# A change to a kernel

A Trainium2 kernel in raw Bass. Each change is traced through the code before it is run; then its result is given, and at the end why.

## The inputs

From the reference program:

~~~python
D_MODEL = 1024
BATCH = 1
SEQ = 2048
DEPTH = 1
F32 = jnp.float32
EPS = 1e-6
N_MEM = 256
D_MIX = D_MODEL
D_A = D_MIX // 4
D_B = D_MIX // 4
D_C = D_MIX // 4
D_D = D_MIX - D_A - D_B - D_C
HG_HEADS = 4
HG_DK = D_A // HG_HEADS
HG_DV = D_A // HG_HEADS
HG_CHUNK = 64
LRU_BLOCKS = 4
LRU_BW = D_B // LRU_BLOCKS
LRU_CONV = 4
LRU_C = 8.0
S5_GROUP = 16
S5_GROUPS = D_C // S5_GROUP
S5_STATE = 64
RW_HEADS = 4
RW_HD = D_D // RW_HEADS
RW_DECAY_LORA = 32
RW_A_LORA = 32
RW_G_LORA = 64
RW_LN_EPS = 64e-5
P_D = 3 * D_D + RW_DECAY_LORA + RW_A_LORA + RW_G_LORA
XA_HEADS = 4
XA_HD = D_MODEL // XA_HEADS
D_FF = 2816
FFN_CONV = 3
IN_SIZES = (D_A, D_A, D_A, D_A, D_B, D_B, D_C, P_D)
P_IN = sum(IN_SIZES)
IN_SPLITS = tuple(int(v) for v in np.cumsum(IN_SIZES)[:-1])
RW_SPLITS = tuple(int(v) for v in np.cumsum((D_D, D_D, D_D, RW_DECAY_LORA, RW_A_LORA, RW_G_LORA))[:-1])
kernel_name = 'hymba_style_hgrn2_rglru_s5_rwkv7_hybrid'
~~~

## The kernel

This version passes the check below. Parts that the changes do not touch are left out, as marked.

~~~python
from contextlib import ExitStack
import concourse.bass as bass
import numpy as np
from concourse import mybir
F32 = mybir.dt.float32
F32R = mybir.dt.float32r
I32 = mybir.dt.int32
ALU = mybir.AluOpType
ACT = mybir.ActivationFunctionType
AX_X = mybir.AxisListType.X
P = 128
SEQ, D_MODEL, N_MEM = 2048, 1024, 256
KT = D_MODEL // P
G2 = 2
TB = 512
NB = SEQ // TB
TC = 128
NCH = SEQ // TC
CB = TB // TC
# ... lines 20 to 34 left out
SCAN = ("q", "k", "cum", "r", "kp", "kk", "b", "csig")
LATE = ("ag", "dg", "bonus", "yb", "yc")
class Signal:
    def __init__(self, sem, n=1, unit=1, seed=0):
        self.sem, self.n, self.unit, self.seed = sem, n, unit, seed
    def at(self, p, k=None, back=0):
        k = self.n if k is None else k + 1
        return self.sem, p * (self.n * self.unit) + ((self.seed - back) * self.n + k) * self.unit
    def seed_by(self, engine):
        engine.sem_inc(self.sem, self.seed * self.n * self.unit)
class Own:
    def __init__(self, engine, sem, p=0, n=0):
        self.engine, self.sem, self.p, self.n, self.k = engine, sem, p, n, 0
    def done(self, instruction, signal=None, k=0):
        if signal is None:
            instruction.then_inc(self.sem, 1)
            self.k += 1
            self.engine.wait_ge(self.sem, self.p * self.n + self.k)
        else:
            instruction.then_inc(signal.sem, 1)
# ... lines 55 to 60 stand in the diff
    def sem(name):
        return ctx.enter_context(nc.semaphore(name))
    n_prm = D["prm"].shape[1]
    prm = sb("prm_sb", [P, n_prm])
    cst = sb("cst", [P, 3 * P + TB])
    derived = sb("derived", [P, 8 * G2])
    masks = mixers.enter_context(nc.sbuf_tensor("masks_sb", [P, 2 * P + len(LEVELS) * HD], F32))
    lora = mixers.enter_context(nc.sbuf_tensor("lora_sb", [P, 6, P], F32))
    lru_w = mixers.enter_context(nc.sbuf_tensor("lru_w_sb", [P, 4, P], F32))
    C = {"prm": prm, "ident": cst[:, 0:P], "headones": cst[:, P:2 * P], "ones": cst[:, 2 * P:3 * P], "reset": cst[:, 3 * P:],
         "pair_mask": masks[:, 0:2 * P].rearrange("p (m n) -> p m n", m=2),
         "level_mask": masks[:, 2 * P:].rearrange("p (m n) -> p m n", n=HD),
         "lora": lora, "lru_w": lru_w, "loaded": sem("constants_loaded"), "loaded_n": 3 * 16,
         "first_loaded": sem("constants_first"), "first_loaded_n": 2 * 16,
         "prepared": sem("constants_prepared")}
# ... lines 76 to 96 left out
        own.done(act.activation(d[5], d[5], ACT.Exp, scale=-1.0))
        own.done(act.activation(d[5], d[5], ACT.Ln, bias=1.0))
# ... lines 99 to 114 left out
SCAN_INPUTS = (("feats", (len(SCAN) - 1, G2, TC)), ("cs", (G2, 1 + TC)), ("va", (G2 * P,)), ("vd", (G2 * P,)))
SCAN_IN = max(2 * sum(int(np.prod(shape)) for _, shape in SCAN_INPUTS), KT * TB + D_MODEL)
def scan_inputs(nc, ctx):
    I = {"space": ctx.enter_context(nc.sbuf_tensor("scan_in", [P, SCAN_IN], F32))}
    at = 0
    for u in range(2):
        for name, shape in SCAN_INPUTS:
            size = int(np.prod(shape))
            x = I["space"][:, at:at + size]
# ... lines 124 to 126 left out
            I[name, u] = x
            at += size
    for u in range(2):
        I["loaded", u] = Signal(nc.alloc_semaphore(f"loaded{u}"), 2, 16)
        I["v_loaded", u] = Signal(nc.alloc_semaphore(f"v_loaded{u}"), 2, 16)
    return I
def load_chunk(sp, D, I, n, u):
    at = bass.ds(n, 1)
    for dst, src in ((I["feats", u], D["scan"][at, :, 0:len(SCAN) - 1]), (I["cs", u][:, :, 1:], D["scan"][at, :, len(SCAN) - 1])):
        names = " ".join("bcd"[:len(src.shape) - 2])
        sp.dma_start(dst, src.rearrange(f"a p {names} -> (a p) {names}")).then_inc(I["loaded", u].sem, 16)
def load_values(sp, D, I, n, u):
# ... lines 139 to 145 stand in the diff
        def bank(name, shape):
            return mem.enter_context(nc.psum_tensor(name, shape, F32))
        def sig(name, n=1, unit=1, seed=0):
            return Signal(nc.alloc_semaphore(name), n, unit, seed)
        WR = 3
        w_ring = sb("w_ring", [P, WR, D_MODEL])
        w_high, w_low = (sb("w_" + n, [P, WR, D_MODEL], F32R) for n in ("high", "low"))
        x_turned = I["space"][:, 0:KT * TB].rearrange("p (k n) -> p k n", k=KT)
        x_tok = I["space"][:, KT * TB:KT * TB + D_MODEL]
# ... lines 155 to 191 left out
        z_mixed, lat_act, k_sq, ss_root, rk_ready = (sig("z_mixed", Z_TILES), sig("lat_act"), sig("k_sq", G2),
                                                     sig("ss_root"), sig("rk_ready", G2))
        conv_done, a_ready, th_ready, om_ready, om_root = (sig("conv_done", 1, 1, 1), sig("a_ready", G2),
                                                           sig("th_ready", G2), sig("om_ready", G2), sig("om_root", G2))
        csig_done = sig("csig_done", G2)
        f_clamped, f_log, lb_log = sig("f_clamped"), sig("f_log"), sig("lb_log")
# ... lines 198 to 206 stand in the diff
        block = mem.enter_context(nc.Block())
        def blocks(run):
            for p in range(NB):
                run(p, p < NB - 1)
        def x_tile(p, j):
            return x_tok if p else first_tok[j]
        @block.sync
        def _(sp):
# ... lines 215 to 230 left out
            def features(p, name, ts=range(G2)):
                part, names = ("scan", SCAN) if name in SCAN else ("late", LATE)
                src = T["h" if name == "yb" else name]
                for t in ts:
                    sp.dma_start(D[part][bass.ds(p * CB, CB), :, names.index(name), t].rearrange("c p n -> p c n"),
                                 src[:, t].rearrange("p (c n) -> p c n", c=CB)).then_inc(stored.sem, 16)
            def tokens(p, name):
                src = {"va": tok[:, :, 0:G2 * P], "cu": tok[:, :, G2 * P:], "vd": v_tok[:]}[name]
                sp.dma_start(D[name][bass.ds(p * CB, CB)].rearrange("c p n -> p c n"), src).then_inc(stored.sem, 16)
# ... lines 240 to 301 left out
            def run(p, has_next, has_before=True):
                for n in range(WR, NF + (WR if has_next else 0)):
# ... lines 304 to 309 left out
                    if not has_next and n == 9:
                        sp.wait_ge(*wide_ready.at(p))
                        sp.wait_ge(*hn_ready.at(p))
                        sp.wait_ge(*stored.at(0))
                        sp.wait_ge(*r_stored.at(0))
                        for u in range(2):
                            load_chunk(sp, D, I, u, u)
                            load_values(sp, D, I, u, u)
# ... lines 318 to 327 left out
                    if n == 9:
                        sp.wait_ge(*z_mixed.at(p, 4))
                        sp.sem_inc(s1_hold, 1)
                        for t in range(G2):
                            out = D["scan"][bass.ds(p * CB, CB), :, SCAN.index("r"), t].rearrange("c p n -> p c n")
                            sp.dma_start(out, z[:, 3 + t, 1:].rearrange("p (c n) -> p c n", c=CB)).then_inc(r_stored.sem, 16)
            r_stored.seed_by(sp)
            stored.seed_by(sp)
# ... lines 336 to 343 stand in the diff
                for n in range(NF):
                    pool.wait_ge(*w_high_ready.at(p, n))
                    pool.tensor_tensor(w_low[:, n % WR], w_ring[:, n % WR], w_high[:, n % WR], ALU.subtract).then_inc(w_split.sem, 1)
            blocks(run)
        @block.tensor
        def _(pe):
# ... lines 350 to 456 left out
        def _(act):
# ... lines 458 to 479 left out
            def run(p, has_next):
# ... lines 481 to 508 left out
                for n in range(Z_TILES):
                    if n == 3:
                        act.wait_ge(*r_stored.at(p, back=1))
# ... lines 512 to 527 left out
                act.wait_ge(*stored.at(p, back=1))
# ... lines 529 to 597 left out
        def _(dve):
# ... lines 599 to 623 left out
            def run(p, has_next):
                own = Own(dve, dve_own, p, 59)
                for n in range(Z_TILES):
                    if n == 3:
                        dve.wait_ge(*r_stored.at(p, back=1))
# ... lines 629 to 646 left out
                dve.wait_ge(*stored.at(p, back=1))
# ... lines 648 to 735 left out
def s5_buffers(nc, ctx):
    def sb(name, shape):
        return ctx.enter_context(nc.sbuf_tensor(name, shape, F32))
    NG, GC, L = S5_GROUPS, S5_WIDTH, S5_BLOCK
    S = {n: sb("s5_" + n, shape) for n, shape in (
        ("raw", [P, 3, NG]), ("sign", [P, 2]), ("b_in", [P, 2, NG, GC]), ("c_in", [P, 2, NG, GC]), ("d_skip", [P, NG]),
        ("re", [P, L + 1, NG]), ("im", [P, L + 1, NG]), ("sre", [P, L + 1, NG]), ("sim", [P, L + 1, NG]), ("simb", [P, L + 1, NG]),
        ("b_bar", [P, 2, NG, GC]), ("b_pad", [P, NG, 3, GC]), ("c_pad", [P, NG, 2 * L, GC]), ("w_p", [P, NG, L, GC]),
        ("step_pow", [P, 2, 2, NG]), ("coef", [P, S5_STEPS, NG, 2]), ("corner", [P, P]), ("tmp", [P, NG, GC]), ("u_sub", [P, 2, L * NG * GC]), ("u_grouped", [P, 2, L * NG * GC]))}
# ... lines 745 to 824 left out
    tt, tmp, c_in, row = dve.tensor_tensor, S5["tmp"], S5["c_in"], S5["c_pad"][:, :, S5_BLOCK - 1 + n]
    me.done(tt(tmp[:], c_in[:, 1], s5_wide(S5["sim"][:, n]), ALU.mult))
    me.done(tt(row, c_in[:, 0], s5_wide(S5["sre"][:, n]), ALU.mult))
    me.done(tt(row, row, tmp[:], ALU.add))
def s5_input_row(dve, me, S5, n):
    tt, tmp, b_bar, row = dve.tensor_tensor, S5["tmp"], S5["b_bar"], S5["w_p"][:, :, S5_BLOCK - 1 - n]
# ... lines 831 to 837 stand in the diff
        def bank(name, shape):
            return mem.enter_context(nc.psum_tensor(name, shape, F32))
        def sig(name, n=1, unit=1, seed=0):
            return Signal(nc.alloc_semaphore(name), n, unit, seed)
        H = G2 * 2
        NL = len(LEVELS)
        NI = NL - 2
        MID = TC // 2 - 1
        feats, cs, va, vd = ([I[name, u] for u in range(2)] for name in ("feats", "cs", "va", "vd"))
# ... lines 847 to 874 left out
        oy = [sb(f"oy{u}", [P, 2, G2, TC]) for u in range(2)]
# ... lines 876 to 881 left out
        Q, K, CUM, R, KP, KK, B = range(len(SCAN) - 1)
        BR, KPK, KPR = range(3)
        loaded, v_loaded = ([I[name, u] for u in range(2)] for name in ("loaded", "v_loaded"))
# ... lines 885 to 891 left out
        y_done, w_ready, x_done = sig("y_done", 2 * NI), sig("w_ready", 2 * NI), sig("x_done", 2 * NI)
        x_out, inv_out = sig("x_out", 2 * (NI - 1)), sig("inv_out")
        cy_done, cy_out, cx_done, cx_out = sig("cy_done"), sig("cy_out"), sig("cx_done"), sig("cx_out", 1, 1, 1)
        turned_k, tok_out = sig("turned_k"), sig("tok_out", 1, 1, 1)
        pairs_a, scored_a, raw_used = sig("pairs_a", 2), sig("scored_a", 2), sig("raw_used")
        diag_out = sig("diag_out", 1, 1, 1)
# ... lines 898 to 904 stand in the diff
        block = mem.enter_context(nc.Block())
        LAST = NCH - 1
        def rows(q):
            return slice(q * HD, (q + 1) * HD)
        def slot(q, t):
            return q * G2 + t
# ... lines 911 to 914 left out
        def iterations(run):
            run(-1, -1, 1, 3, False)
            for i in range(NCH):
                run(i, i // 2, i % 2, min(3, LAST - i), True)
        @block.sync
        def _(sp):
            for s in stored:
                s.seed_by(sp)
            def run(i, k, u, steps, has_b):
                if steps > 0 and i > 0:
                    sp.wait_ge(*out_done.at(i + 1, back=2))
                    load_values(sp, D, I, i + 1, 1 - u)
                if steps > 2:
                    sp.wait_ge(*raw_used.at(i + 1))
                    load_chunk(sp, D, I, i + 3, 1 - u)
                if has_b:
                    sp.wait_ge(*oy_out.at(i))
                    sp.dma_start(D["oy"][bass.ds(i, 1)].rearrange("a p k t n -> (a p) k t n"), oy[u][:]).then_inc(stored[u].sem, 16)
            for name in ("raw", "sign"):
# ... lines 934 to 944 stand in the diff
            def sides(x, b):
                x = x.rearrange("p t (g h b) -> p t g h b", h=2, b=b)
                return x[:, :, :, 0], x[:, :, :, 1]
            def prepare(p, k, u):
                pool.wait_ge(*loaded[u].at(k))
                q, kk, cum = feats[u][:, Q], feats[u][:, K], feats[u][:, CUM]
# ... lines 951 to 985 left out
        def _(act):
# ... lines 987 to 1012 left out
            def run(i, k, u, steps, has_b):
# ... lines 1014 to 1026 left out
                for level in range(NI - 1):
# ... lines 1028 to 1038 left out
                    if level == 1 and has_b:
                        act.wait_ge(*out_done.at(i))
                        act.wait_ge(*stored[u].at(k, back=1))
                        act.activation(oy[u][:].rearrange("p k t n -> p (k t n)"), ps_t[:, 0], ACT.Copy).then_inc(oy_out.sem, 1)
# ... lines 1043 to 1083 left out
        def _(dve):
# ... lines 1085 to 1143 left out
            def run(i, k, u, steps, has_b):
# ... lines 1145 to 1189 left out
                elif i == NCH - 1:
# ... lines 1191 to 1428 left out
KV_IN_S5, KV_IN_MIX, KV_RING = 5, 6, 6
def memory_buffers(nc):
    top = nc.sbuf_top // 32 * 32 - MEM_KEPT
    M = {"base": top}
    for name, shape in (("mn", [P, KT, N_MEM]), ("ring", [P, KV_RING, D_MODEL]), ("kv", [P, 2 * KT, N_MEM])):
        M[name] = nc.alloc_sbuf_tensor_at("mem_" + name, shape, F32, offset=top)
        top += 4 * int(np.prod(shape[1:]))
    return M
def key_or_value(pe, M, n, out, loaded):
    pe.wait_ge(*loaded)
# ... lines 1439 to 1445 stand in the diff
        def sig(name, n=1, unit=1, seed=0):
            return Signal(nc.alloc_semaphore(name), n, unit, seed)
        NG, NP, GC, L = S5_GROUPS, S5_STATE, S5_WIDTH, S5_BLOCK
        NS = SEQ // L
        HALF = NS // 2
        PASSES5 = S5_STEPS + 1
# ... lines 1452 to 1455 left out
        gate = I["space"][:, 0:GATE].rearrange("p (t n) -> p t n", t=G2)
        w_glu = I["space"][:, GATE:GATE + GLU].rearrange("p (k t n) -> p k t n", k=G2, t=G2)
# ... lines 1458 to 1465 left out
        yt = sb("yt", [P, G2, SEQ])
# ... lines 1467 to 1473 left out
        for space, parts in ((gate[:].rearrange("p t n -> p (t n)"), 2), (yt[:].rearrange("p t n -> p (t n)"), 2), (inv[:], 1),
                             (S5["u_grouped"][:, 0], 1)):
            step += [space[:, m * NG * P:(m + 1) * NG * P].rearrange("p (g n) -> p g n", g=NG) for m in range(parts)]
        assert DEAD_BEFORE_KEPT <= M["base"] and nc.sbuf_base <= M["base"] + 4 * (KT * N_MEM + KV_RING * D_MODEL)
# ... lines 1478 to 1486 left out
        wt_done, wt_out = sig("wt_done", 4), sig("wt_out", 4)
        v_done, v_out = sig("v_done", NBANK), sig("v_out", NBANK)
        m_ready, m_ready_act = sig("m_ready", S5_STEPS - ON_ACT), sig("m_ready_act", ON_ACT)
        l_done, l_out = sig("l_done", PASSES5 * NBANK), sig("l_out", PASSES5 * NBANK)
        y_done, y_out = sig("y_done5", NBANK), sig("y_out5", NBANK)
        yt_done, yt_out = sig("yt_done", NBANK), sig("yt_out", NBANK)
# ... lines 1493 to 1501 stand in the diff
        block = mem.enter_context(nc.Block())
        @block.sync
        def _(sp):
            sp.dma_start(w_glu[:], D["s5_glu"]).then_inc(loaded.sem, 16)
            def load_kv(n):
                sp.dma_start(M["ring"][:, n % KV_RING], D["wkv"][n]).then_inc(kv_in[n % KV_RING].sem, 16)
            sp.wait_ge(*y_done.at(0))
            sp.wait_ge(*l_out.at(0))
            sp.dma_start(m_t, D["mem"].rearrange("(j p) n -> p j n", p=P)).then_inc(m_in.sem, 16)
            for n in range(KV_RING):
                load_kv(n)
            for b in range(NB):
                sp.wait_ge(*yc_ready.at(0, b))
                if b >= 2:
                    sp.wait_ge(*kv_done.at(0, b - 2))
# ... lines 1517 to 1526 stand in the diff
                act.wait_ge(*u_turned.at(0, n))
                act.activation(u_g[:, 2 * n:2 * n + 2].rearrange("p g n -> p (g n)"), ps[:, n], ACT.Copy).then_inc(u_out.sem, 1)
            for n in range(4):
                act.wait_ge(*wt_done.at(0, n))
                act.activation(w_in[:, 4 * n:4 * n + 4].rearrange("p g n -> p (g n)"), ps[:, 4 + n], ACT.Copy).then_inc(wt_out.sem, 1)
            for n in range(NBANK):
# ... lines 1533 to 1546 left out
            act.wait_ge(*m_in.at(0))
# ... lines 1548 to 1557 left out
            for n in range(NBANK):
                t, b = n // NB, n % NB
                act.wait_ge(*glu_done.at(0, n))
                act.activation(gate[:, t, b * TB:(b + 1) * TB], ps[:, n], ACT.Sigmoid, bias=col("s5_b_glu", t)).then_inc(glu_out.sem, 1)
            for b in range(NB):
                for t in range(G2):
                    act.wait_ge(*o_ready.at(0, t * NB + b))
                    act.activation(sq[:, t, b * TB:(b + 1) * TB], yt[:, t, b * TB:(b + 1) * TB], ACT.Square).then_inc(sq_ready.sem, 1)
            for b in range(NB):
                act.wait_ge(*n_out.at(0, b))
                act.activation(inv[:, b * TB:(b + 1) * TB], inv[:, b * TB:(b + 1) * TB], ACT.Sqrt).then_inc(n_root.sem, 1)
                if b < 2:
                    for k in range(4 * b, 4 * b + 4):
                        act.wait_ge(*m_turned.at(0, k // 2))
                        act.activation(M["mn"][:, k], ps[:, 4 + k // 2, k % 2 * N_MEM:(k % 2 + 1) * N_MEM], ACT.Copy,
                                       scale=col("xa_mem_norm", k)).then_inc(mn_ready.sem, 1)
            for n in range(KV_IN_S5):
                act.wait_ge(*kv_done.at(0, n))
                act.activation(M["kv"][:, n], ps[:, 4 + n % 4, 0:N_MEM], ACT.Copy).then_inc(kv_out.sem, 1)
        @block.vector
        def _(dve):
            me = Own(dve, own_v)
            tt, ts, stt = dve.tensor_tensor, dve.tensor_scalar, dve.scalar_tensor_tensor
            ADD, MUL = ALU.add, ALU.mult
            dve.memset(h[:, :, 0, HALF:], 0.0)
            def make_step(n):
                tt(step[n].rearrange("p g (a m) -> p g a m", a=2),
                   S5["corner"][:].rearrange("p (b a m) -> p b a m", a=2, b=1).broadcast_to([P, NG, 2, NP]),
                   S5["coef"][:, n].rearrange("p g (a b) -> p g a b", b=1).broadcast_to([P, NG, 2, NP]), MUL).then_inc(m_ready.sem, 1)
            for n in range(2):
                make_step(n)
            for n in range(4):
                dve.wait_ge(*t_done.at(0, n))
                for g in range(4 * n, 4 * n + 4):
                    last = stt(taps[:, g], ident, d_skip[:, g:g + 1], ps[:, n, g % 4 * P:(g % 4 + 1) * P], MUL, ADD)
                last.then_inc(t_out.sem, 1)
            for n in range(2, S5_STEPS - ON_ACT):
                make_step(n)
            for n in range(PASSES5):
# ... lines 1597 to 1602 left out
            for n in range(NBANK):
                half, t, j = n // 4, n // 2 % 2, n % 2 * 4
                dve.wait_ge(*yt_done.at(0, n))
                to = yt[:, t].rearrange("p (s h l) -> p h l s", h=2, l=L)[:, half, j:j + 4]
# ... lines 1607 to 1611 left out
            for n in range(NBANK):
                t, b = n // NB, n % NB
# ... lines 1614 to 1616 left out
                tt(yt[:, t, at], yt[:, t, at], gate[:, t, at], MUL).then_inc(o_ready.sem, 1)
            for b in range(NB):
# ... lines 1619 to 1621 left out
            for b in range(NB):
# ... lines 1623 to 1626 left out
                for t in range(G2):
                    last = stt(yt[:, t, at], yt[:, t, at], col("s5_norm", t), inv[:, at], MUL, MUL)
                last.then_inc(yc_ready.sem, 1)
        @block.tensor
        def _(pe):
# ... lines 1632 to 1691 left out
            for n in range(NBANK):
                t, b = n // NB, n % NB
                pe.wait_ge(*yt_out.at(0))
                pe.wait_ge(*loaded.at(0))
                for k in range(G2):
                    mm = pe.matmul(ps[:, n], w_glu[:, k, t], yt[:, k, b * TB:(b + 1) * TB], start=k == 0, stop=k == G2 - 1)
# ... lines 1698 to 1706 left out
            for b in range(NB):
                pe.wait_ge(*glu_out.at(0, b))
                pe.wait_ge(*sq_ready.at(0, G2 * b + 1))
                for k in range(G2):
                    mm = pe.matmul(ps[:, b], ones, sq[:, k, b * TB:(b + 1) * TB], start=k == 0, stop=k == G2 - 1)
                mm.then_inc(n_done.sem, 1)
            pe.wait_ge(*mn_ready.at(0))
            for n in range(KV_IN_S5):
                if n >= 4:
# ... lines 1716 to 1722 stand in the diff
        def sig(name, n=1, unit=1, seed=0):
            return Signal(nc.alloc_semaphore(name), n, unit, seed)
        D_HALF = D_MODEL // 2
        PIECES = 4
        PK = KT // PIECES
        w_raw = sb("w_out_raw", [P, KT, D_MODEL])
        w = [sb(f"w_out_{n}", [P, KT, D_MODEL], F32R) for n in ("high", "low")]
        x_t = [sb(f"m_x{u}", [P, D_MODEL]) for u in range(2)]
        oy = [sb(f"m_oy{u}", [P, 2, G2, TC]) for u in range(2)]
# ... lines 1732 to 1739 left out
        assert nc.sbuf_base <= M["base"]
        headones, col = C["headones"], C["col"]
        KV0, KV1 = KV_IN_S5, KV_IN_S5 + KV_IN_MIX
        w_in = [sig(f"w_out_in{j}", 1, 16) for j in range(PIECES)]
        w_high, w_split = sig("w_out_high", PIECES), sig("w_out_split", PIECES)
        loaded = [sig(f"m_loaded{u}", 3, 16) for u in range(2)]
        x_loaded = [sig(f"m_x_loaded{u}", 1, 16) for u in range(2)]
# ... lines 1747 to 1753 stand in the diff
        block = mem.enter_context(nc.Block())
        AG, DG, BONUS = range(3)
        def tiles(fori, parts, first):
            first()
            for p in range(2):
                parts(p, 0, p % 2, p > 0, True, True)
            with fori(0, NCH // 2 - 2) as i:
                for u in range(2):
                    parts(2 * i + 2 + u, i + 1, u, True, True, True)
            for p in (NCH - 2, NCH - 1):
                parts(p, NCH // 2 - 1, p % 2, True, p < NCH - 1, False)
        @block.sync
        def _(sp):
            def load(p, u):
                at = bass.ds(p, 1)
                sp.dma_start(oy[u][:], D["oy"][at].rearrange("a p k t n -> (a p) k t n")).then_inc(loaded[u].sem, 16)
# ... lines 1770 to 1772 left out
            def load_x(p, u):
                sp.dma_start(x_t[u][:], D["x"][bass.ds(p * TC, TC)]).then_inc(x_loaded[u].sem, 16)
            def hold(at):
                sp.wait_ge(*at)
                sp.sem_inc(sp_hold, 1)
            def store(p, u):
# ... lines 1779 to 1784 stand in the diff
                    at = slice(j * PK, (j + 1) * PK)
                    sp.dma_start(w_raw[:, at], D["w_out"][:, at]).then_inc(w_in[j].sem, 16)
                for n in range(KV_RING + 2, KV1):
                    load_kv(n)
                for p in range(2):
                    load_x(p, p)
# ... lines 1791 to 1796 stand in the diff
            def parts(p, i, u, has_before, has_next, has_after):
                if has_after:
                    hold(S["mixed"].at(p))
                    load(p + 2, u)
                if has_before:
                    store(p - 1, 1 - u)
                    if has_next:
                        hold(h1_stored.at(p - 1))
# ... lines 1805 to 1811 stand in the diff
        def _(pe):
            S["w_done"].seed_by(pe)
            def fin1(p, u):
                pe.wait_ge(*S["fin_sq"].at(p))
                pe.matmul(ps_m[:, 0, 0:G2 * TC], headones, sq_o[:].rearrange("p t n -> p (t n)"), start=True, stop=True)
                pe.matmul(ps_m[:, 0, G2 * TC:], headones, oy[u][:, 1].rearrange("p t n -> p (t n)"), start=True,
                          stop=True).then_inc(S["fin1"].sem, 1)
            def fin2(p):
                pe.wait_ge(*S["cent_sq"].at(p))
                pe.matmul(ps_m[:, 1, 0:G2 * TC], headones, sq_y[:].rearrange("p t n -> p (t n)"), start=True,
                          stop=True).then_inc(S["fin2"].sem, 1)
            def kv(n):
# ... lines 1824 to 1830 stand in the diff
                fin1(0, 0)
                kv(KV0 + 1)
                fin2(0)
                for n in range(KV0 + 2, KV1):
                    kv(n)
                fin1(1, 1)
# ... lines 1837 to 1852 left out
        def _(pool):
            def finish(p, u):
                pool.wait_ge(*S["rstd"].at(p))
                o = whole[u][:, 0:G2]
                Own(pool, own_pool, p, 1).done(pool.tensor_tensor(o, oy[u][:, 0], head_var[:, 0], ALU.mult))
# ... lines 1858 to 1863 left out
        def _(act):
            def fin_sq(p, u, i):
                act.wait_ge(*loaded[u].at(i))
                act.activation(sq_o[:], oy[u][:, 0], ACT.Square).then_inc(S["fin_sq"].sem, 1)
            def cent_sq(p, u):
                act.wait_ge(*S["centred"].at(p))
                act.activation(sq_y[:], oy[u][:, 1], ACT.Square).then_inc(S["cent_sq"].sem, 1)
# ... lines 1871 to 1878 left out
            def keep_kv(n):
                act.wait_ge(*kv_done.at(0, n))
                act.activation(M["kv"][:, KV0 + n], ps_kv[:, n % 2, 0], ACT.Copy).then_inc(kv_out.sem, 1)
# ... lines 1882 to 1906 left out
        def _(dve):
            S["h1_ready"].seed_by(dve)
            def centre(p, u):
# ... lines 1910 to 1912 left out
                y = oy[u][:, 1].rearrange("p t n -> p (t n)")
                dve.scalar_tensor_tensor(y, ps_m[:, 0, G2 * TC:], -1.0 / HD, y, ALU.mult, ALU.add).then_inc(S["centred"].sem, 1)
            def finish(p, u):
# ... lines 1916 to 1922 left out
                me.done(dve.tensor_tensor(y, oy[u][:, 1], head_var[:, 1], ALU.mult))
# ... lines 1924 to 1955 left out
            residual(NCH - 1, (NCH - 1) % 2, NCH // 2 - 1)
# ... lines 1957 to 1963 left out
def ffn_head(nc, D):
    base = nc.sbuf_base
    F = {"base": base}
# ... lines 1967 to 1984 left out
    sem = nc.alloc_semaphore
# ... lines 1986 to 2003 left out
        for what, side, name, to, sums in (("t", "t1", "p5", t5, t5_sum), ("w", "s1", "p5", w5, w5_sum), ("t", "t2", "p6", t6, t6_sum)):
            act.wait_ge(F[what + "_added"][side], 1)
            act.activation(to[:, 0], sums[:, 1], ACT.Copy).then_inc(F[what + "_high"][name], 1)
    def on_dve(dve):
# ... lines 2008 to 2012 left out
        dve.wait_ge(F["beside"]["b22"], 16)
        dve.wait_ge(F["t_added"]["t1"], 1)
        dve.tensor_tensor(t6_sum[:, 1], b22, t5_sum[:, 1], ALU.subtract).then_inc(F["t_added"]["t2"], 1)
        dve.tensor_tensor(b12, b22, b12, ALU.subtract).then_inc(F["t_added"]["t3"], 1)
        for what, name, to, sums in (("t", "p5", t5, t5_sum), ("w", "p5", w5, w5_sum)):
            dve.wait_ge(F[what + "_high"][name], 1)
# ... lines 2019 to 2025 stand in the diff
        def sig(name, n=1, unit=1, seed=0):
            return Signal(nc.alloc_semaphore(name), n, unit, seed)
        MT = N_MEM // P
        KVT = 2 * KT
        HDT = XA_HD // P
        D_HALF = D_MODEL // 2
# ... lines 2032 to 2034 left out
        with ExitStack() as pre:
            def psb(name, shape):
                return pre.enter_context(nc.sbuf_tensor(name, shape, F32))
            NW, KV0 = KV_RING, KV_IN_S5 + KV_IN_MIX
            kv, ring = M["kv"], M["ring"]
            assert nc.sbuf_base <= M["base"]
# ... lines 2041 to 2057 left out
            with nc.Block() as block:
# ... lines 2059 to 2093 left out
                def _(pe):
                    for n in range(KV0, KVT):
                        if n >= KV0 + 4:
                            pe.wait_ge(*kv_out.at(0, n - 4 - KV0))
                        for k in range(KT):
                            mm = pe.matmul(ps[:, n % 4, 0:N_MEM], ring[:, n % NW, k * P:(k + 1) * P], M["mn"][:, k],
# ... lines 2100 to 2145 left out
        ps_s = mem.enter_context(nc.psum_tensor("ps_score", [P, 2, TB], F32))
        ps_v = mem.enter_context(nc.psum_tensor("ps_v", [P, 2, TB], F32))
        ps_h = mem.enter_context(nc.psum_tensor("ps_h", [P, 2, TB], F32))
        ps_m = mem.enter_context(nc.psum_tensor("ps_turned", [P, 2, TB], F32))
        SCALE = XA_HD ** -0.5
        x_loaded = [sig(f"s3_x_loaded{u}", 1, 16) for u in range(NX)]
        names = ("ss1", "ms1_ready", "root1", "hn_scaled", "turned0", "turned1", "hn_out0", "hn_out1", "score_done",
# ... lines 2153 to 2159 stand in the diff
        LAST = NCH - 1
        def tiles(fori, parts):
            for c in range(2):
                parts(0, c, False, c == 1, True, True)
            with fori(0, (NCH - 4) // NX) as i:
                for c in range(2, 2 + NX):
                    parts(i, c, True, True, True, True)
            for c in (NX - 2, NX - 1):
                parts(NCH // NX - 1, c, True, True, c == NX - 2, False)
# ... lines 2169 to 2171 left out
        def _(sp):
            h3_stored.seed_by(sp)
            def load_x(i, c):
                sp.dma_start(buffer(c)[:], D["h1"][bass.ds((NX * i + c) * TC, TC)]).then_inc(x_loaded[c % NX].sem, 16)
# ... lines 2176 to 2178 left out
            def store_h2(i, c):
                hold(S["h2_scaled"].at(NX * i + c))
                sp.dma_start(D["h2"][bass.ds((NX * i + c) * TC, TC)], buffer(c)[:]).then_inc(h2_stored.sem, 16)
            def store_turned(p):
                hold(S["h3_out1"].at(p))
                sp.dma_start(D["h3t"][:, :, bass.ds(p * TC, TC)].rearrange("k p n -> p k n"), h3_t[:]).then_inc(h3_stored.sem, 16)
            def parts(i, c, has_two_before, has_before, has_next, has_two_next):
                if has_two_before:
                    store_h2(i, c - 2)
                    if not has_next:
                        sp.wait_ge(*h3_stored.at(NCH // 2))
                        sp.wait_ge(*S["score_done"].at(LAST))
                        F["load"](sp)
                    if has_two_next:
                        hold(h2_stored.at(NX * i + c - 2))
                if has_two_next:
# ... lines 2195 to 2208 stand in the diff
                pe.wait_ge(*S[ready].at(p))
                for b in range(2):
                    for k in range(4):
                        mm = pe.transpose(ps[:, b, k * P:(k + 1) * P], src[:, (4 * b + k) * P:(4 * b + k + 1) * P], ident)
                    mm.then_inc(S[dones[b]].sem, 1)
            def turn_hn(p):
# ... lines 2215 to 2252 left out
        def _(act):
# ... lines 2254 to 2286 left out
            act.wait_ge(*S["h2_ready"].at(NCH - 1))
            squares(NCH - 1, ms2, "ss2")
            root(NCH - 1, ms2, "ms2_ready", "root2")
        @block.vector
        def _(dve):
# ... lines 2292 to 2314 left out
            def turned_h2(p):
                dve.wait_ge(*h3_stored.at(p, back=1))
# ... lines 2317 to 2350 left out
            norm1(0, 0)
            turned_hn(0)
            tiles(nc.vector.Fori, parts)
            turned_h2(NCH - 2)
            F["on_dve"](dve)
            residual(NCH - 1, NCH - 1)
# ... lines 2357 to 2363 stand in the diff
        def sem(name):
            return nc.alloc_semaphore(name)
        def sems(prefix, names):
            return {n: sem(f"{prefix}_{n}") for n in names}
        GT, GROUPS, HK = 2 * TB, SEQ // (2 * TB), FFN_HK
        SETS, DOWNS = GROUPS * FF_T, NB * FF_T
# ... lines 2370 to 2472 left out
        def _(sp):
# ... lines 2474 to 2504 left out
            def load_h2(b):
                sp.dma_start(residual(b), D["h2"][b * TB:(b + 1) * TB].rearrange("(t p) n -> p t n", p=P))\
# ... lines 2507 to 2511 left out
            for s in range(SETS):
# ... lines 2513 to 2519 left out
                if s:
                    store_gate(s - 1)
                if s == LAST:
                    sp.wait_ge(t_split["p3"], 2)
                    sp.wait_ge(t_added["t1"], 2)
                    load_tokens("b21", 1)
# ... lines 2526 to 2531 stand in the diff
                    load_tokens("b22", 1)
                if s == SETS - 4:
                    sp.wait_ge(t_split["p2"], 2)
                    sp.wait_ge(t_added["t4"], 2)
                    load_down(0)
                    sp.wait_ge(t_split["p7"], 2)
                    load_down(1)
                store_value(s)
            for n in range(DOWNS):
                b, f = divmod(n, FF_T)
                if n + RING < DOWNS:
                    sp.wait_ge(down_split, n + 1)
                    load_down(n + RING)
# ... lines 2545 to 2550 stand in the diff
                    sp.wait_ge(multiplied["p1"], SETS)
                    sp.dma_start(gain, D["final_gain"]).then_inc(gain_in, 16)
                if n == 14:
                    sp.wait_ge(multiplied["p3"], SETS)
                    load_h2(1)
                if b and 5 <= f < 5 + CB:
                    store_out(b - 1, f - 5)
                if f == 12 and 2 <= b + 1 < NB:
                    sp.wait_ge(out_stored[(b + 1) % 2], 16 * CB * ((b + 1) // 2))
                    load_h2(b + 1)
            for t in range(CB):
                store_out(NB - 1, t)
            for u in range(2):
                sp.wait_ge(out_stored[u], 16 * CB * (NB // 2))
# ... lines 2565 to 2599 left out
        def _(act):
# ... lines 2601 to 2663 left out
                act.wait_ge(ms_ready, b * CB + t + n)
                act.activation(rms[:, t:t + n], rms[:, t:t + n], ACT.Sqrt).then_inc(root_ready, n)
            w_sum_round("p6", "s2", 0)
            t_raw_round("p3", "b22", 0)
            t_sum_round("p4", "t4", 0)
            w_raw_round("p4", 0, 1, 1)
            w_sum_round("p3", "s4", 0)
            t_raw_round("p1", "b11", 0)
            w_raw_round("p1", 0, 0, 0)
            t3_round(0)
            w_sum_round("p7", "s3", 0)
            t_raw_round("p2", "b21", 0)
            for s in range(SETS):
                g, j = divmod(s, FF_T)
                more, turn = s + 1 < SETS, g + 1 < GROUPS and j == FF_T - 1
                w_raw_round("p2", s, 0, 1)
                if s:
                    tap_gate(s - 1)
# ... lines 2682 to 2722 left out
            for t in range(CB):
                square(NB - 1, t)
                root(NB - 1, t, 1)
        @block.vector
        def _(dve):
# ... lines 2728 to 2838 left out
            s2_sum_first()
            t4_sum(0)
            s4_sum(0)
            t_sum_low("p6", 0)
            w_sum_low("p6", 0)
            t_sum_low("p4", 0)
            w_raw_low("p4", 0, 1, 1)
            t_raw_low("p3", "b22", 0)
            w_sum_low("p3", 0)
            t_raw_low("p1", "b11", 0)
            w_raw_low("p1", 0, 0, 0)
            t_low("p7", 0, tokens("b12", 0))
            t_raw_low("p2", "b21", 0)
            for s in range(SETS):
                g, j = divmod(s, FF_T)
                more, turn = s + 1 < SETS, g + 1 < GROUPS and j == FF_T - 1
                if s:
                    sum_c11(s - 1)
# ... lines 2857 to 2943 left out
            dve.wait_ge(h2_in[(NB - 1) % 2], 16 * ((NB - 1) // 2 + 1))
            for t in range(CB):
                for c in range(2):
                    add(NB - 1, t, c)
                if t:
                    mean(NB - 1, t - 1, 1)
                    invert(NB - 1, t - 1, 1)
                    scale(NB - 1, t - 1)
            mean(NB - 1, CB - 1, 1)
            invert(NB - 1, CB - 1, 1)
            scale(NB - 1, CB - 1)
# ... lines 2955 to 2972 left out
    at, n = {}, 0
    for name, a in parts.items():
        at[name] = n
# ... lines 2976 to 3026 left out
    a["w_up"] = i["ffn_w_up"][0].reshape(KT, P, 2, FF_T, P).transpose(3, 1, 2, 0, 4).reshape(FF_T, P, 2, D_MODEL)
    a["w_down"] = i["ffn_w_down"][0].reshape(FF_T, P, D_MODEL)
    a["final_gain"] = np.broadcast_to(i["final_norm"], (P, D_MODEL))
    return {n: np.ascontiguousarray(v) for n, v in a.items()}, at
SCRATCH = {"scan": (NCH, P, len(SCAN), G2, TC), "late": (NCH, P, len(LATE), G2, TC), "va": (NCH, P, G2 * P), "cu": (NCH, P, G2 * P),
           "vd": (NCH, P, G2 * P), "oy": (NCH, P, 2, G2, TC), "h1": (SEQ, D_MODEL), "h2": (SEQ, D_MODEL), "h3t": (KT, P, SEQ),
# ... lines 3033 to 3057 stand in the diff
    arrays, prm_at = lay_out({name: np.asarray(a) for name, a in inputs.items()})
    nc = bacc.Bacc("TRN2", target_bir_lowering=False, num_devices=1)
    D = {n: nc.dram_tensor("in_" + n, a.shape, F32, kind="ExternalInput").ap() for n, a in arrays.items()}
    D["prm_at"] = prm_at
    for n, shape in SCRATCH.items():
        D[n] = nc.dram_tensor("scratch_" + n, shape, F32, kind="Internal").ap()
    D["out"] = nc.dram_tensor("out", (SEQ, D_MODEL), F32, kind="ExternalOutput").ap()
# ... lines 3065 to 3067 left out
~~~

## The check

Each version is built for the chip and then run in the instruction-level simulator with its race detector on. The run must end, and the outputs must be finite and agree with the reference within bounds. A version can fail by a data race, a semaphore race, a deadlock, NaN or inf, wrong values, a read of memory that it has not written, or a refusal by the build. The simulator fills memory that was never written with NaN and refuses most reads of bytes that still belong to an earlier tile. The race detector takes semaphore waits and drains, with what follows from them, as order. Queue order serves between TensorE's matmuls and transposes, except in the row-tile case below; on another engine it does not order a compute instruction's write after an earlier compute instruction's read, whatever the distance. It also counts as data races, when nothing orders them, two engines on one PSUM bank and 32-partition quadrant, reads included; two matmuls from different row tiles of one tiling mode into one bank and quadrant; and two Pool instructions in which different Q7 cores both read or both write the same 16 partitions, the cores being counted from each operand's start partition. A wait on an engine's compute instruction covers its earlier compute instructions. Most reads of SBUF or PSUM bytes last written under another tensor's name are refused, padding included.

## Change 1, to the kernel above

~~~diff
--- before.py
+++ after.py
@@ -55,6 +55,13 @@
             self.engine.wait_ge(*signal.at(self.p, k))
     def check(self):
         assert self.k == self.n, f"{self.k} instructions of its own in a pass, {self.n} were said"
+def last_stores(nc):
+    def sig(name, n=1, seed=0):
+        return Signal(nc.alloc_semaphore(name), n, 16, seed)
+    return {"scan": sig("stored", (len(SCAN) + 3) * G2 + 3, 1), "r": sig("r_stored", G2, 1),
+            "oy": [sig(f"oy_stored{u}", 1, 1) for u in range(2)], "yc": [sig(f"yc_stored{b}", G2) for b in range(NB)],
+            "kv_in": [sig(f"s5_kv_in{u}", 2) for u in range(KV_RING)],
+            "h1": sig("h1_stored"), "h2": sig("h2_stored"), "h3": sig("h3_stored", 1, 1)}
 def load_constants(nc, ctx, mixers, D):
     def sb(name, shape, dt=F32):
         return ctx.enter_context(nc.sbuf_tensor(name, shape, dt))
@@ -139,7 +146,7 @@
     at = bass.ds(n, 1)
     for name in ("va", "vd"):
         sp.dma_start(I[name, u], D[name][at].rearrange("a p b -> (a p) b")).then_inc(I["v_loaded", u].sem, 16)
-def project_and_prepare(nc, ctx, D, C, I):
+def project_and_prepare(nc, ctx, D, C, I, LS):
     with ExitStack() as mem:
         def sb(name, shape, dt=F32):
             return mem.enter_context(nc.sbuf_tensor(name, shape, dt))
@@ -198,9 +205,9 @@
         k_ready = sig("k_ready")
         out_b, out_b_sq, b_root = sig("out_b"), sig("out_b_sq"), sig("b_root")
         ag_gated, ag_ready, cum_ready = sig("ag_gated"), sig("ag_ready"), sig("cum_ready")
-        r_stored = sig("r_stored", G2, 16, 1)
+        r_stored = LS["r"]
         dve_end = sig("dve_end", 1, 1, 1)
-        stored = sig("stored", (len(SCAN) + 3) * G2 + 3, 16, 1)
+        stored = LS["scan"]
         dve_own, act_own = sig("s1_dve_own").sem, sig("s1_act_own").sem
         norm_dve = sig("norm_dve_own").sem
         s1_hold = sig("s1_hold").sem
@@ -336,8 +343,6 @@
             for p in range(NB):
                 run(p, p < NB - 1, p > 0)
             store_last(NB - 1)
-            sp.wait_ge(*stored.at(NB - 1))
-            sp.wait_ge(*r_stored.at(NB - 1))
         @block.gpsimd
         def _(pool):
             def run(p, has_next):
@@ -831,7 +836,7 @@
     me.done(tt(tmp[:], b_bar[:, 1], s5_wide(S5["simb"][:, n]), ALU.mult))
     me.done(tt(row, b_bar[:, 0], s5_wide(S5["re"][:, n]), ALU.mult))
     me.done(tt(row, row, tmp[:], ALU.add))
-def scan_chunks(nc, ctx, D, C, S5, I):
+def scan_chunks(nc, ctx, D, C, S5, I, LS):
     with ExitStack() as mem:
         def sb(name, shape, dt=F32):
             return mem.enter_context(nc.sbuf_tensor(name, shape, dt))
@@ -898,7 +903,7 @@
         rhs_done, rhs_ready, sa_done, sa_ready, ds_done = (sig(n) for n in (
             "rhs_done", "rhs_ready", "sa_done", "sa_ready", "ds_done"))
         states, out_done, oy_out = sig("states", 1, 1, 2), sig("out_done", 1, 1, 2), sig("oy_out", 1, 1, 2)
-        stored = [sig(f"oy_stored{u}", 1, 16, 1) for u in range(2)]
+        stored = LS["oy"]
         own = {n: sig("s2_own_" + n).sem for n in ("dve_a", "dve_b", "start", "s5", "s5_act")}
         s5_loaded, s5_tables, u_in = sig("s5_loaded", 2, 16), sig("s5_tables", 4, 16), sig("u_in", 1, 16)
         decay_arg, dt_done, angle, sines = sig("decay_arg"), sig("dt_done"), sig("angle"), sig("sines")
@@ -934,11 +939,11 @@
                 sp.dma_start(S5[name][:], D["s5_" + name]).then_inc(s5_loaded.sem, 16)
             for name, src in (("b_in", "s5_b"), ("c_in", "s5_c"), ("d_skip", "s5_d"), ("corner", "s5_corner")):
                 sp.dma_start(S5[name][:], D[src]).then_inc(s5_tables.sem, 16)
+            sp.wait_ge(*LS["scan"].at(NB - 1))
+            sp.wait_ge(*LS["r"].at(NB - 1))
             src = D["cu"].rearrange("c n x -> (c n x)").rearrange("(s h m) -> s h m", h=2, s=P)
             sp.dma_start(S5["u_sub"][:], src).then_inc(u_in.sem, 16)
             iterations(run)
-            for s in stored:
-                sp.wait_ge(*s.at(NCH // 2 - 1))
         @block.gpsimd
         def _(pool):
             PARTS = (range(0, 3), range(3, NL))
@@ -1439,7 +1444,7 @@
     for k in range(KT):
         mm = pe.matmul(out, M["ring"][:, n % KV_RING, k * P:(k + 1) * P], M["mn"][:, k], start=k == 0, stop=k == KT - 1)
     return mm
-def state_space(nc, ctx, D, C, S5, M, I):
+def state_space(nc, ctx, D, C, S5, M, I, LS):
     with ExitStack() as mem:
         def sb(name, shape, dt=F32):
             return mem.enter_context(nc.sbuf_tensor(name, shape, dt))
@@ -1493,9 +1498,9 @@
         glu_done, glu_out = sig("glu_done", NBANK), sig("glu_out", NBANK)
         o_ready, sq_ready = sig("o_ready", NBANK), sig("sq_ready", NBANK)
         n_done, n_out, n_root, yc_ready = sig("n_done", NB), sig("n_out", NB), sig("n_root", NB), sig("yc_ready", NB)
-        stored = sig("yc_stored", NB * G2, 16)
+        stored = LS["yc"]
         own_v, own_a = sig("s5_dve_own").sem, sig("s5_act_own").sem
-        m_in, kv_in = sig("s5_m_in", 1, 16), [sig(f"s5_kv_in{u}", 2, 16) for u in range(KV_RING)]
+        m_in, kv_in = sig("s5_m_in", 1, 16), LS["kv_in"]
         m_squared, m_ms, m_root, m_inv, m_scaled = (sig("s5_m_" + n) for n in ("squared", "ms", "root", "inv", "scaled"))
         m_turned, mn_ready = sig("s5_m_turned", MT * KT // 4), sig("s5_mn_ready", KT)
         kv_done, kv_out = sig("s5_kv_done", KV_IN_S5), sig("s5_kv_out", KV_IN_S5)
@@ -1517,10 +1522,7 @@
                     load_kv(KV_RING + b - 2)
                 for t in range(G2):
                     sp.dma_start(D["late"][b * CB:(b + 1) * CB, :, len(LATE) - 1, t].rearrange("c p n -> p c n"),
-                                 yt[:, t, b * TB:(b + 1) * TB].rearrange("p (c n) -> p c n", c=CB)).then_inc(stored.sem, 16)
-            sp.wait_ge(*stored.at(0))
-            for n in range(KV_RING):
-                sp.wait_ge(*kv_in[n].at(0, int(n < 2)))
+                                 yt[:, t, b * TB:(b + 1) * TB].rearrange("p (c n) -> p c n", c=CB)).then_inc(stored[b].sem, 16)
         @block.scalar
         def _(act):
             for n in range(NBANK):
@@ -1716,7 +1718,7 @@
                     pe.wait_ge(*kv_out.at(0, n - 4))
                 key_or_value(pe, M, n, ps[:, 4 + n % 4, 0:N_MEM], kv_in[n % KV_RING].at(0, 0)).then_inc(kv_done.sem, 1)
 PASSES = ((0, 0), (0, 1), (1, 0))
-def mix_out(nc, ctx, D, C, M):
+def mix_out(nc, ctx, D, C, M, LS):
     with ExitStack() as mem:
         def sb(name, shape, dt=F32):
             return mem.enter_context(nc.sbuf_tensor(name, shape, dt))
@@ -1747,7 +1749,7 @@
         names = {"fin_sq": 0, "fin1": 0, "centred": 0, "cent_sq": 0, "fin2": 0, "var_ready": 0, "var_root": 0, "rstd": 0,
                  "y_mixed": 0, "o_mixed": 0, "mix_high": 0, "mixed": 0, "w_done": 2, "h1_ready": 2}
         S = {n: sig("m_" + n, 1, 1, seed) for n, seed in names.items()}
-        h1_stored = sig("h1_stored", 1, 16)
+        h1_stored = LS["h1"]
         kv_in = [sig(f"m_kv_in{u}", 2, 16) for u in range(KV_RING)]
         kv_done, kv_out = sig("m_kv_done", KV_IN_MIX), sig("m_kv_out", KV_IN_MIX)
         own_fin, own_pool, sp_hold = (sig("m_own_" + n).sem for n in ("fin", "pool", "hold"))
@@ -1779,6 +1781,9 @@
                 hold(S["h1_ready"].at(p))
                 sp.dma_start(D["h1"][bass.ds(p * TC, TC)], x_t[u][:]).then_inc(h1_stored.sem, 16)
             def first():
+                for s in LS["oy"]:
+                    sp.wait_ge(*s.at(NCH // 2 - 1))
+                sp.wait_ge(*LS["yc"][0].at(0))
                 for p in range(2):
                     load(p, p)
                 for j in range(PIECES):
@@ -1791,6 +1796,8 @@
                 for n in range(KV1, KV1 + KV_RING):
                     sp.wait_ge(*kv_done.at(0, n - KV_RING - KV0))
                     load_kv(n)
+                for s in LS["yc"][1:]:
+                    sp.wait_ge(*s.at(0))
             def load_kv(n):
                 src = D["wkv"][n] if n < 2 * KT else D["wq_t"][n - 2 * KT]
                 sp.dma_start(M["ring"][:, n % KV_RING], src).then_inc(kv_in[n % KV_RING].sem, 16)
@@ -1805,7 +1812,6 @@
                         load_x(p + 1, 1 - u)
             tiles(nc.sync.Fori, parts, first)
             store(NCH - 1, (NCH - 1) % 2)
-            sp.wait_ge(*h1_stored.at(NCH - 1))
             for n in range(KV1, KV1 + KV_RING):
                 sp.wait_ge(kv_in[n % KV_RING].sem, 16 * (1 + (KV_RING + 2 <= n - KV_RING < KV1)))
         @block.tensor
@@ -1824,7 +1830,7 @@
                 at = n - KV0
                 if at >= 2:
                     pe.wait_ge(*kv_out.at(0, at - 2))
-                ready = (kv_in[n % KV_RING].sem, 16 if n >= KV_RING + 2 else 0)
+                ready = (kv_in[n % KV_RING].sem, 16) if n >= KV_RING + 2 else LS["kv_in"][n % KV_RING].at(0, int(n >= KV_RING))
                 key_or_value(pe, M, n, ps_kv[:, at % 2, 0], ready).then_inc(kv_done.sem, 1)
             def first():
                 kv(KV0)
@@ -2019,7 +2025,7 @@
             dve.tensor_tensor(to[:, 1], sums[:, 1], to[:, 0], ALU.subtract).then_inc(F[what + "_split"][name], 1)
     F["load"], F["on_act"], F["on_dve"] = load, on_act, on_dve
     return F
-def attend_memory(nc, ctx, D, C, M, F):
+def attend_memory(nc, ctx, D, C, M, F, LS):
     with ExitStack() as mem:
         def sb(name, shape, dt=F32):
             return mem.enter_context(nc.sbuf_tensor(name, shape, dt))
@@ -2153,7 +2159,7 @@
                  "top_ready", "exp_done", "prob_ready", "p_turned0", "p_turned1", "p_high0", "p_high1", "p_out0", "p_out1",
                  "v_done", "h2_ready", "ss2", "ms2_ready", "root2", "h2_scaled", "turned2", "turned3", "h3_out0", "h3_out1")
         S = {n: sig("s3_" + n) for n in names}
-        h2_stored, h3_stored = sig("h2_stored", 1, 16), sig("h3_stored", 1, 16, 1)
+        h2_stored, h3_stored = LS["h2"], LS["h3"]
         own_hn_high = sig("s3_own_hn_high").sem
         own = {n: sig("s3_own_" + n).sem for n in ("dve_soft", "dve_n1", "dve_n2", "dve_hn", "sp_hold")}
         block = mem.enter_context(nc.Block())
@@ -2195,14 +2201,13 @@
                     load_x(i, c + 2)
                 if has_two_before:
                     store_turned(NX * i + c - 2)
+            sp.wait_ge(*LS["h1"].at(NCH - 1))
             for c in range(2):
                 load_x(0, c)
             tiles(nc.sync.Fori, parts)
             for p in (NCH - 2, NCH - 1):
                 store_h2(0, p)
                 store_turned(p)
-            sp.wait_ge(*h2_stored.at(NCH - 1))
-            sp.wait_ge(*h3_stored.at(NCH - 1))
         @block.tensor
         def _(pe):
             def turn(ps, src, ready, dones, p):
@@ -2357,7 +2362,7 @@
             mean(NCH - 1, ms2, "ss2", "ms2_ready")
             scale(NCH - 1, NCH - 1, "dve_n2", ms2, "root2", h2_tok, "h2_scaled")
             turned_h2(NCH - 1)
-def gated_mlp(nc, ctx, D, C, F):
+def gated_mlp(nc, ctx, D, C, F, LS):
     with ExitStack() as mem:
         def sb(name, shape, dt=F32):
             return mem.enter_context(nc.sbuf_tensor(name, shape, dt))
@@ -2526,6 +2531,7 @@
                     sp.wait_ge(t_split["p1"], 2)
                     load_w(s + 2)
                 if s == LAST - 3:
+                    sp.wait_ge(*LS["h3"].at(NCH - 1))
                     sp.wait_ge(t_split["p7"], 1)
                     load_tokens("b12", 1)
                     sp.wait_ge(t_split["p1"], 1)
@@ -2545,6 +2551,7 @@
                 if n == 1:
                     store_gate(SETS - 1)
                 if n == 6:
+                    sp.wait_ge(*LS["h2"].at(NCH - 1))
                     sp.wait_ge(multiplied["p7"], SETS)
                     load_h2(0)
                 if n == 10:
@@ -3033,25 +3040,26 @@
            "gates": (FF_T, P, SEQ), "values": (FF_T, P, 2 + SEQ)}
 def build(nc, D):
     with ExitStack() as ctx:
+        LS = last_stores(nc)
         with ExitStack() as mixers:
             C = load_constants(nc, ctx, mixers, D)
             I = scan_inputs(nc, mixers)
             with nc.cleanup_on_exit():
-                project_and_prepare(nc, ctx, D, C, I)
+                project_and_prepare(nc, ctx, D, C, I, LS)
             with ExitStack() as s5:
                 S5 = s5_buffers(nc, s5)
                 with nc.cleanup_on_exit():
-                    scan_chunks(nc, ctx, D, C, S5, I)
+                    scan_chunks(nc, ctx, D, C, S5, I, LS)
                 M = memory_buffers(nc)
                 with nc.cleanup_on_exit():
-                    state_space(nc, ctx, D, C, S5, M, I)
+                    state_space(nc, ctx, D, C, S5, M, I, LS)
         with nc.cleanup_on_exit():
-            mix_out(nc, ctx, D, C, M)
+            mix_out(nc, ctx, D, C, M, LS)
         F = ffn_head(nc, D)
         with nc.cleanup_on_exit():
-            attend_memory(nc, ctx, D, C, M, F)
+            attend_memory(nc, ctx, D, C, M, F, LS)
         with nc.cleanup_on_exit():
-            gated_mlp(nc, ctx, D, C, F)
+            gated_mlp(nc, ctx, D, C, F, LS)
 def kernel(**inputs):
     import concourse.bacc as bacc
     from concourse.bass_utils import run_bass_kernel_spmd
~~~

### Trace

1. Hunks, in diff order.
- `last_stores(nc)`: 17 semaphores allocated before any `cleanup_on_exit`: `scan`, `r`, `oy` x2, `yc` x4, `kv_in` x6, `h1`, `h2`, `h3`.
- `project_and_prepare`: `stored` and `r_stored` come from `LS`; the two closing sp waits go.
- `scan_chunks`: `stored = LS["oy"]`; two sp waits are added before the `u_sub` load; the closing wait on both `oy` stores goes.
- `state_space`: `yc` is split per b; `kv_in` comes from `LS`; the closing waits on stores and ring loads go.
- `mix_out`: waits for `oy` and `yc[0]` at the start of `first()`, for `yc[1:]` at its end; the closing `h1` wait goes; PE gets a `kv_in` wait.
- `attend_memory`: an `h1` wait before the first `load_x`; the closing `h2` and `h3` waits go.
- `gated_mlp`: an `h3` wait at `s == LAST - 3` and an `h2` wait at `n == 6`.
- `build`: passes `LS`.

2. Counts. `scan` has n = (8+3)*2+3 = 25, unit 16, seed 1. The stores without r are 7 scan features and 4 late features, two tiles each (22), plus `va`, `cu`, `vd`: 25. `at(3)` = 3*400 + 50*16 = 2000 = 400 seed + 4*400. `r`: `at(3)` = 96 + 64 = 160 = 32 + 4*32. Both are seeded by sp in phase 1. These close.

3. `oy`: each u gets 8 stores. `at(7)` = 112 + 32 = 144 = 16 seed + 8*16, with `s.seed_by(sp)` still in `scan_chunks`. `yc[b]`: n = 2, `at(0)` = 32, two stores per b. `h1.at(15)` = 256, 16 stores. `h3` has seed 1: `at(15)` = 240 + 32 = 272 = 16 + 256, seeded in `attend_memory`. No wait exceeds what is supplied, so no hang shows.

4. Ring. `state_space` loads n = 0..5, then 6 and 7 at b = 2 and 3 after `kv_done.at(0, b - 2)`. In `mix_out`, PE n = 5 waits slot 5 at `at(0, 0)` = 16; n = 6 and 7 wait slots 0 and 1 at `at(0, 1)` = 32. n = 8..10 use the local `kv_in` at 16. Could the 16-wait of `state_space` on slot 0 be met by load 6? Load 6 is issued only after `kv_done` for n = 0, which follows that wait. The ring reads close.

5. DRAM read after write. `load_chunk` in phase 1 takes chunks 0 and 1 after `stored.at(0)` and `r_stored.at(0)`. In phase 2 the `u_sub` load and `iterations` follow the new `scan` and `r` waits on the same sp stream. `mix_out` loads `oy` and `late` for chunks 0 and 1 after `oy` and `yc[0]` (b = 0 covers chunks 0..3); chunk 2 onwards comes in `parts`, after `yc[1:]`. `attend_memory` loads `h1` after its wait. `load_tokens` "b12" of set 1 follows the `h3` wait, and `load_h2(0)` the `h2` wait. Whether an earlier `load_tokens` or `F["load"]` reads `h3t` too early lies partly in left-out lines; the passing `F["load"]` wait `h3_stored.at(NCH // 2)` stands before the change as well. The printed DRAM reads close.

6. The removed waits had a second duty. A store reads its SBUF source until it completes, and the Trainium skill's DMA page says the completion semaphore is the only order available: placing transfers on one queue is not a substitute. After a phase's `ExitStack` closes, its SBUF is handed to the next phase. Does something still hold the next writers behind the old stores?

7. Phase 1 to 2. The last `store_last` transfers read `T[...]`, `tok`, `v_tok`. In phase 2 only sp waits for them. Sp itself issues the S5 `raw`, `sign`, `b_in`, `c_in`, `d_skip`, `corner` loads before the wait. `raw` through `d_skip` need about 4.4 KB at the base, where phase 1 had `w_ring` (12 KiB), not a store source. `corner` starts near 38 KB, past the three rings at 36 KiB; its old owner is left out. Pool begins `prepare` on `loaded[u].at(k)`, which phase 1 already posted for chunks 0 and 1, so its writes do not depend on sp's new wait. Exact overlap is not printed; the order is missing for any overlap of Pool's first writes with those last transfers' sources.

8. Phase 2 to 3 is clearer. The last stores are `sp.dma_start(D["oy"]..., oy[u][:])` for i = 14 (u = 0) and i = 15 (u = 1). Each `oy[u]` is 2*2*128*4 = 2048 bytes per partition, allocated in `scan_chunks`' own `mem`, above S5. The store of i = 15 is issued after `oy_out.at(15)`, at the end of sp's stream. Formerly `for s in stored: sp.wait_ge(...)` held sp, and with it the block's end, until both had read their source. Now nothing in `state_space` names `LS["oy"]`; the first wait is in `mix_out`.

9. Is the `oy` space reused in `state_space`? Its `mem` starts where `scan_chunks`' `mem` started, just above S5, and holds `yt` (2*2048*4 = 16 KiB) and more; the `mem_` tensors occupy the top from `M["base"]` (`mn` 8 KiB, `ring` 24 KiB, `kv` 16 KiB). The assertion `nc.sbuf_base <= M["base"] + 4 * (KT * N_MEM + KV_RING * D_MODEL)` shows the phase designed to run up into that top region. So the freed range that held `oy` is covered nearly entirely by buffers that this phase writes: Vector's `dve.memset(h[:, :, 0, HALF:], 0.0)` and step matrices, Scalar's copies, sp's loads. Exact offsets are in left-out lines, but a gap of just the right place is improbable.

10. Could an end-of-block barrier or drain supply the order? The Trainium skill's PSUM page describes a drain as waiting for the engine to be idle, and a DMA runs on the separate SDMA engines. `cleanup_on_exit` is not printed, so no DMA wait can be credited to it. Could a data dependency help? `y_done`, `l_out`, `yc_ready` and the others in `state_space` chain among engines, none back to `oy_stored`. A write over `oy` by Vector's memset or its first step matrices, which wait for nothing, is therefore unordered with the store's read.

11. The same pattern recurs. `yc[1:]` stores read `yt` while `mix_out` already loads `w_raw`, `oy` and `x_t` and its engines compute; only `yc[0]` is waited first. The last `h1` store reads `x_t[1]` while `attend_memory`'s first block runs, before the sp wait on `h1`. The last `h2` and `h3t` stores read their tiles while `gated_mlp` starts, the waits coming many sets later. Each is a possible write after read.

12. Weighing. Counts, seeds and DRAM reads hold. The fault met first is an SBUF source of an unfinished store being overwritten by the next phase: between phases 1 and 2 already where buffers overlap, and on firmer ground between `scan_chunks` and `state_space`, which has no `oy` wait at all. The detector would report a data race. Remaining doubt lies in the unseen offsets and block exit.

Verdict before the run: it fails with a data race (chance of passing: 14 in 100).

### Result

The version failed with a data race.

~~~text
RaceCondition: Single-core race (core 0)
WRITE(small0) without proper synchronization with prior op READ(t_ag) that updates stored to 1936, but this WRITE only waited on stored >= 1600. The prior op is SDMA packets on HWDGE queue of SP (qSPDynamicHW) engines 0,1,2,3,4,5,6,7,8,9,10,11,12,13,14,15 (#248 on engine 0).
Prior Instruction I-458 :  SP DMACopy out=[dt.float32@scratch_late_set+1966208:[[1280, 128], [163840, 4], [1, 128]]] in=[dt.float32@t_ag_set+512:[[1024, 128], [128, 4], [1, 128]]] queue=qSPDynamicHW mode=Copy oob_is_err=True cce_op=AluOpType.bypass single_packet=False ant_dge_precooked=True  update:S[stored]+=16
Current Instruction I-6927 : DVE TensorScalarPtr wait:S[loaded0]>=32 out=[dt.float32@small0_set:[[12, 128], [1, 2]]] in=[dt.float32@scan_in_set+1856:[[5124, 128], [129, 2]], 0.6065306597126334] op0=AluOpType.mult reverse0=False op1=AluOpType.bypass reverse1=False apply_transpose=False is_tensor_scalar_addr=False is_scalar_tensor_tensor=False is_tensor_tensor_scan=False negate_second_output=False 
~~~

## Why change 1 failed

Another version passed the same check. Against the failing version (the hunks that bear on the fault; 2 others are left out):

~~~diff
--- before.py
+++ after.py
@@ -58,8 +58,7 @@
 def last_stores(nc):
     def sig(name, n=1, seed=0):
         return Signal(nc.alloc_semaphore(name), n, 16, seed)
-    return {"scan": sig("stored", (len(SCAN) + 3) * G2 + 3, 1), "r": sig("r_stored", G2, 1),
-            "oy": [sig(f"oy_stored{u}", 1, 1) for u in range(2)], "yc": [sig(f"yc_stored{b}", G2) for b in range(NB)],
+    return {"oy": [sig(f"oy_stored{u}", 1, 1) for u in range(2)], "yc": [sig(f"yc_stored{b}", G2) for b in range(NB)],
             "kv_in": [sig(f"s5_kv_in{u}", 2) for u in range(KV_RING)],
             "h1": sig("h1_stored"), "h2": sig("h2_stored"), "h3": sig("h3_stored", 1, 1)}
 def load_constants(nc, ctx, mixers, D):
@@ -205,9 +204,9 @@
         k_ready = sig("k_ready")
         out_b, out_b_sq, b_root = sig("out_b"), sig("out_b_sq"), sig("b_root")
         ag_gated, ag_ready, cum_ready = sig("ag_gated"), sig("ag_ready"), sig("cum_ready")
-        r_stored = LS["r"]
+        r_stored = sig("r_stored", G2, 16, 1)
         dve_end = sig("dve_end", 1, 1, 1)
-        stored = LS["scan"]
+        stored = sig("stored", (len(SCAN) + 3) * G2 + 3, 16, 1)
         dve_own, act_own = sig("s1_dve_own").sem, sig("s1_act_own").sem
         norm_dve = sig("norm_dve_own").sem
         s1_hold = sig("s1_hold").sem
@@ -343,6 +342,8 @@
             for p in range(NB):
                 run(p, p < NB - 1, p > 0)
             store_last(NB - 1)
+            sp.wait_ge(*stored.at(NB - 1))
+            sp.wait_ge(*r_stored.at(NB - 1))
         @block.gpsimd
         def _(pool):
             def run(p, has_next):
@@ -939,8 +940,6 @@
                 sp.dma_start(S5[name][:], D["s5_" + name]).then_inc(s5_loaded.sem, 16)
             for name, src in (("b_in", "s5_b"), ("c_in", "s5_c"), ("d_skip", "s5_d"), ("corner", "s5_corner")):
                 sp.dma_start(S5[name][:], D[src]).then_inc(s5_tables.sem, 16)
-            sp.wait_ge(*LS["scan"].at(NB - 1))
-            sp.wait_ge(*LS["r"].at(NB - 1))
             src = D["cu"].rearrange("c n x -> (c n x)").rearrange("(s h m) -> s h m", h=2, s=P)
             sp.dma_start(S5["u_sub"][:], src).then_inc(u_in.sem, 16)
             iterations(run)
@@ -1586,6 +1585,8 @@
                 tt(step[n].rearrange("p g (a m) -> p g a m", a=2),
                    S5["corner"][:].rearrange("p (b a m) -> p b a m", a=2, b=1).broadcast_to([P, NG, 2, NP]),
                    S5["coef"][:, n].rearrange("p g (a b) -> p g a b", b=1).broadcast_to([P, NG, 2, NP]), MUL).then_inc(m_ready.sem, 1)
+            for done in LS["oy"]:
+                dve.wait_ge(*done.at(NCH // 2 - 1))
             for n in range(2):
                 make_step(n)
             for n in range(4):
@@ -2677,6 +2678,8 @@
             w_sum_round("p3", "s4", 0)
             t_raw_round("p1", "b11", 0)
             w_raw_round("p1", 0, 0, 0)
+            for name in ("h2", "h3"):
+                act.wait_ge(*LS[name].at(NCH - 1))
             t3_round(0)
             w_sum_round("p7", "s3", 0)
             t_raw_round("p2", "b21", 0)
@@ -2852,6 +2855,8 @@
             w_raw_low("p4", 0, 1, 1)
             t_raw_low("p3", "b22", 0)
             w_sum_low("p3", 0)
+            for name in ("h2", "h3"):
+                dve.wait_ge(*LS[name].at(NCH - 1))
             t_raw_low("p1", "b11", 0)
             w_raw_low("p1", 0, 0, 0)
             t_low("p7", 0, tokens("b12", 0))
~~~

The message's pair is the phase-1 store of `ag` (I-458, reading `t_ag` and raising `stored` to 1936) and I-6927, where Vector writes `small0` in phase 2 with only `loaded0 >= 32`.

Change 1 deleted `sp.wait_ge(*stored.at(NB - 1))`, a wait for 3*400 + 50*16 = 2000, from the end of `project_and_prepare`. Its replacement in `scan_chunks` holds only sp. Vector needs nothing from sp there: `load_chunk` for chunks 0 and 1 was already issued in phase 1, in the last pass at `n == 9`, so 32 on `loaded0` can arrive early. The last count of `stored` known to Vector is `dve.wait_ge(*stored.at(p, back=1))` at p = 3, 1200 + 400 = 1600, which is the message's figure. `small0` reuses freed bytes of `t_ag`; the message shows the overlap, the printed offsets do not.

The repair makes `stored` and `r_stored` local again, restores both closing waits and drops the late ones. That is a cure.

The deciding rule is from the DMA page of the Trainium skill: the completion semaphore orders a transfer. A chip could store `small0` data in `late`, depending on timing (not run).

The trace in hindsight. Step 6 decided it, and step 7 named the mechanism: chunks 0 and 1 post `loaded[u]` in phase 1, so an engine starts without sp. It watched Pool; the message has Vector. Recounted, 2000, 160, 144, 256 and 272 all hold. 

Step 7 left the overlap open, and the message settles it. Step 9 rested on left-out offsets; the passing version waits for `LS["oy"]` on Vector before `make_step`, so that second fault is likely real, though no message names it. Of step 11, `h2` and `h3` get waits on Scalar and Vector in `gated_mlp`; `yc[1:]` and `h1` get none in the printed repair, and it passes. Whether a chip is safe there stays open.

To carry over. When the closing wait on a phase's sp-issued stores moves into the next phase, check that every other engine writing the freed SBUF is ordered after them, by a wait or what follows from one, not just the queue that reads the stored DRAM; inputs prefetched earlier can let those engines start at once.
